# A change to a kernel

A Trainium2 kernel in Tile. Each change is traced through the code before it is run; then its result is given, and at the end why.

## The inputs

From the reference program:

~~~python
D_MODEL = 2048
BATCH = 1
SEQ = 256
DEPTH = 1
FOX_HEADS = 8
FOX_HD = 128
FOX_WIDTH = FOX_HEADS * FOX_HD
Q_BLOCK = 128
MLSTM_HEADS = 4
MLSTM_DQK = 128
MLSTM_DV = 256
MLSTM_QK_WIDTH = MLSTM_HEADS * MLSTM_DQK
MLSTM_V_WIDTH = MLSTM_HEADS * MLSTM_DV
MLSTM_CHUNK = 64
D_FF = 5632
CONV_W = 3
EPS = 1e-6
OFF_FQ = 0
OFF_FK = OFF_FQ + FOX_WIDTH
OFF_FV = OFF_FK + FOX_WIDTH
OFF_FF = OFF_FV + FOX_WIDTH
OFF_MQ = OFF_FF + FOX_HEADS
OFF_MK = OFF_MQ + MLSTM_QK_WIDTH
OFF_MV = OFF_MK + MLSTM_QK_WIDTH
OFF_MO = OFF_MV + MLSTM_V_WIDTH
OFF_MI = OFF_MO + MLSTM_V_WIDTH
OFF_MF = OFF_MI + MLSTM_HEADS
OFF_GA = OFF_MF + MLSTM_HEADS
OFF_GM = OFF_GA + D_MODEL
D_IN = OFF_GM + D_MODEL
kernel_name = "hybrid_fox_mlstm_convffn"
_drawn_inputs = setup_inputs
def setup_inputs(seed: int = 0) -> dict:
    key = jax.random.key(seed)
    ks = jax.random.split(key, 20)
    nrm = lambda k, shape, s: jax.random.normal(k, shape, jnp.float32) * s
    L = DEPTH
    return {
        "x": nrm(ks[0], (BATCH, SEQ, D_MODEL), 1.0),
        "norm1_g": 1.0 + nrm(ks[1], (L, D_MODEL), 0.1),
        "w_in": nrm(ks[2], (L, D_MODEL, D_IN), D_MODEL ** -0.5),
        "fox_f_bias": jnp.linspace(1.0, 4.0, FOX_HEADS, dtype=jnp.float32)[None] + nrm(ks[3], (L, FOX_HEADS), 0.1),
        "q_norm_g": 1.0 + nrm(ks[4], (L, FOX_HD), 0.1),
        "k_norm_g": 1.0 + nrm(ks[5], (L, FOX_HD), 0.1),
        "m_i_bias": nrm(ks[6], (L, MLSTM_HEADS), 0.1),
        "m_f_bias": jnp.linspace(3.0, 6.0, MLSTM_HEADS, dtype=jnp.float32)[None] + nrm(ks[7], (L, MLSTM_HEADS), 0.1),
        "m_norm_g": 1.0 + nrm(ks[8], (L, MLSTM_HEADS, MLSTM_DV), 0.1),
        "w_proj_a": nrm(ks[9], (L, FOX_WIDTH, D_MODEL), FOX_WIDTH ** -0.5),
        "w_proj_m": nrm(ks[10], (L, MLSTM_V_WIDTH, D_MODEL), MLSTM_V_WIDTH ** -0.5),
        "w_out": nrm(ks[11], (L, D_MODEL, D_MODEL), D_MODEL ** -0.5),
        "norm2_g": 1.0 + nrm(ks[12], (L, D_MODEL), 0.1),
        "w_up": nrm(ks[13], (L, D_MODEL, 2 * D_FF), D_MODEL ** -0.5),
        "conv_w": nrm(ks[14], (L, CONV_W, 2 * D_FF), CONV_W ** -0.5),
        "conv_b": nrm(ks[15], (L, 2 * D_FF), 0.02),
        "w_down": nrm(ks[16], (L, D_FF, D_MODEL), D_FF ** -0.5),
    }
def setup_inputs(seed=0):
    import zlib
    import numpy as np
    out = dict(_drawn_inputs(seed))
    spreads = {}
    factors = {'q_norm_g': 3.284, 'k_norm_g': 2.945, 'm_i_bias': 200.0, 'conv_b': 4.05}
    for name, (base, spread) in spreads.items():
        noise = np.random.default_rng([zlib.crc32(name.encode()), seed]).standard_normal(out[name].shape)
        drawn = base * np.exp(spread * noise) if base else spread * noise
        out[name] = __import__('jax').numpy.asarray(drawn.astype(out[name].dtype))
    for name, factor in factors.items():
        out[name] = (out[name] * factor).astype(out[name].dtype)
    return out
~~~

## The kernel

This version passes the check below. Parts that the changes do not touch are left out, as marked.

~~~python
from contextlib import ExitStack
import numpy as np
import concourse.bass as bass
import concourse.tile as tile
from concourse import mybir
from concourse._compat import with_exitstack
from concourse.masks import make_causal_mask, make_identity, make_upper_triangular
F32 = mybir.dt.float32
F32R = mybir.dt.float32r
BF16 = mybir.dt.bfloat16
AF = mybir.ActivationFunctionType
ALU = mybir.AluOpType
AX = mybir.AxisListType
P = 128
D = 2048
S = 256
KD = D // P
FH, FD = 8, 128
MH, MDK, MDV = 4, 128, 256
FOXW = FH * FD
MW = MH * MDV
DFF = 5632
NF = DFF // P
EPS = 1e-6
BIG = 1e30
NG = 16
MOG = (348, 346, 346)
# ... lines 28 to 37 stand in the diff
    const = ctx.enter_context(tc.tile_pool(name="const", bufs=1))
    wpool = ctx.enter_context(tc.tile_pool(name="wpool", bufs=3))
    big = ctx.enter_context(tc.tile_pool(name="big", bufs=1))
    work = ctx.enter_context(tc.tile_pool(name="work", bufs=2))
    dram = ctx.enter_context(tc.tile_pool(name="dram", bufs=1, space=bass.MemoryType.DRAM))
    psacc = ctx.enter_context(tc.tile_pool(name="psacc", bufs=4, space=bass.MemoryType.PSUM))
    psaux = ctx.enter_context(tc.tile_pool(name="psaux", bufs=4, space=bass.MemoryType.PSUM))
    def acc_tile(name):
        return psacc.tile([P, 512], F32, tag="acc", name=name)
    def aux_tile(name):
# ... lines 48 to 54 stand in the diff
    def small(name, shape, bufs=4):
        return work.tile(shape, F32, tag=f"s_{name}", bufs=bufs, name=name)
# ... lines 57 to 63 stand in the diff
    for i in range(8):
        add_chunk(a["w_mog0"][i], 2 * (MOG[0] + MOG[1]))
    add_b(a["w_mog1"], MOG[2])
    def add_pairs(ap, patterns):
        for i, kind in enumerate("".join(patterns)):
            pieces = ("b", "b21", "t13", "t24") if kind == "S" else ("whole", "whole")
            add_chunk(ap[i], 2048, pieces)
    for name in ("w_fox", "w_mqk", "w_mv"):
        add_b(a[name], 512)
# ... lines 73 to 88 stand in the diff
        nc.sync.dma_start(raws[i][:, c], src[:, c])
    def split_sub(j):
        if j >= len(subs_of) or j in subs:
            return
        i, s, kind = subs_of[j]
        load_chunk(i)
        if j < KD:
            put(hT[j][:, 0, :], hT[j][:, 1, :], xT[j], cst[:, C_G1 + j : C_G1 + j + 1])
        n = 512 if kind == "b21" else chunks[i][1] // 2
        raw, sums = raws[i], s_tiles.get("sums")
        if kind == "whole":
# ... lines 100 to 108 stand in the diff
                raw[:, :512].unsqueeze(1).to_broadcast([P, 2, 512]),
                src.rearrange("p (i c) -> p i c", i=2), ALU.subtract,
            )
        elif kind == "b21":
            src = raw[:, 1536:]
            nc.vector.tensor_tensor(sums[:, 1024:1536], raw[:, 1024:1536], sums[:, :512], ALU.subtract)
        elif kind == "t13":
            src = sums[:, :1024]
            nc.vector.tensor_tensor(sums[:, 1536:], raw[:, 1536:], sums[:, 1024:1536], ALU.subtract)
        else:
            src = sums[:, 1024:]
        wh = wpool.tile([P, 1024], F32R, tag="wh", bufs=3, name=f"wh{j}")
        wl = wpool.tile([P, 1024], F32R, tag="wl", bufs=3, name=f"wl{j}")
        nc.scalar.activation(wh[:, :n], src, AF.Copy)
        nc.vector.tensor_tensor(wl[:, :n], src, wh[:, :n].bitcast(F32), ALU.subtract)
        subs[j] = (wh[:, :n], wl[:, :n])
    state = {"sub": 0}
    def next_sub(ahead=2):
        j = state["sub"]
        state["sub"] = j + 1
        i = subs_of[j][0]
        for c in range(i, i + 3):
            load_chunk(c)
        for q in range(j, j + ahead):
            split_sub(q)
        return subs.pop(j)
    tasks = []
    def run_tasks(n):
        for _ in range(min(n, len(tasks))):
            tasks.pop(0)()
# ... lines 139 to 145 stand in the diff
                out=lo, in0=src, scalar=scale, in1=hi.bitcast(F32), op0=ALU.mult, op1=ALU.subtract
            )
    def operand(name, n=KD):
        ts = [a8(f"{name}{i}", [4, 2, S], F32R) for i in range((n + 3) // 4)]
        return [ts[k // 4][:, k % 4] for k in range(n)], [
# ... lines 151 to 157 stand in the diff
        sv = scratch("sv", [P, n * P])
        s2, s3, s4 = (sv[:, i * P : (i + 1) * P] for i in range(3))
        s1 = sv[:, 3 * P :] if keep else a21
        nc.vector.tensor_tensor(s3, a21, a11, ALU.subtract)
        nc.vector.tensor_tensor(s1, a21, a22, ALU.add)
        nc.vector.tensor_tensor(s2, s1, a11, ALU.subtract)
        nc.vector.tensor_tensor(s4, a12, s2, ALU.subtract)
        put(dst[0], dst[1], sv)
    def mm(out, lhsT, rhs, start, stop):
        nc.tensor.matmul(out, lhsT, rhs, start=start, stop=stop)
    def product_b(outs, act, k, wh, wl, first, last):
        for tok in range(2):
            t = slice(tok * P, (tok + 1) * P)
            for o, w in zip(outs[tok], wh):
                mm(o, act[k][:, 1, t], w, first, False)
            for o, w in zip(outs[tok], wh):
                mm(o, act[k][:, 0, t], w, False, False)
            for o, w in zip(outs[tok], wl):
                mm(o, act[k][:, 0, t], w, False, last)
    def block_b(name, act, n_k, n, k0=0, per_chunk=1, pool=acc_tile):
        outs = [[pool(f"{name}_{tok}")[:, :n]] for tok in range(2)]
        for k in range(0, n_k, 2):
            wh, wl = next_sub()
            for q in range(2):
                ws = slice(q * n, (q + 1) * n)
# ... lines 183 to 186 left out
            if k % 4 == 2:
                run_tasks(per_chunk)
        return [o[0] for o in outs]
    def products_a(z, act, ks, wh, wl, first, last):
        for q, k in enumerate(ks):
            ws = slice(q * P, (q + 1) * P)
            mm(z, wh[:, ws], act[k].rearrange("p l s -> p (l s)"), first and q == 0, False)
            mm(z[:, :S], wl[:, ws], act[k][:, 0, :], False, last and q == len(ks) - 1)
    def half_a(z, act, s, tasks_per_sub=1):
        wh, wl = next_sub()
        products_a(z, act, range(8 * s, 8 * s + 8), wh, wl, s == 0, s == 1)
        run_tasks(tasks_per_sub)
    def block_a(name, act, pool=acc_tile):
        z = pool(name)
        for s in range(2):
            half_a(z, act, s)
        return z
    def s_block(name, pairs, s_ops, pattern, pools, dst, add=True, per_piece=0):
        q = [[pools[0](f"{name}q{tok}{h}") for h in range(2)] for tok in range(2)]
        ps, late, left = {}, [], pattern.count("S")
        n_s = left
        def prod(out, x, w, c, first, last):
            wh, wl = w[0][:, c * 512 : (c + 1) * 512], w[1][:, c * 512 : (c + 1) * 512]
            mm(out, x[1], wh, first, False)
            mm(out, x[0], wh, False, False)
            mm(out, x[0], wl, False, last)
        def piece():
            w = next_sub(3)
            for _ in range(min(2, len(late))):
                late.pop(0)()
            run_tasks(per_piece)
            return w
        def tt(o, x, y):
            late.append(lambda: nc.vector.tensor_tensor(o, x, y, ALU.add))
        for m, kind in enumerate(pattern):
            def op(i, tok):
                t = slice(tok * P, (tok + 1) * P)
                return pairs[m][:, i, 0, t], pairs[m][:, i, 1, t]
            if kind == "p":
                last = m == len(pattern) - 1
                ws = [piece(), piece()] if last else []
                todo = (
                    [(i, tok, h) for h in range(2) for tok in range(2) for i in range(2)] if last
                    else [(i, tok, h) for i in range(2) for h in range(2) for tok in range(2)]
                )
                for i, tok, h in todo:
                    if i == len(ws):
                        ws.append(piece())
                    prod(q[tok][h], op(i, tok), ws[i], 1 - h, m == 0 and i == 0, last and i == 1)
# ... lines 236 to 245 stand in the diff
            w = piece()
            prod(ps[5], s1, w, 0, first, last)
            prod(ps[7], s3, w, 1, first, last)
            w = piece()
            prod(ps[6], s2, w, 0, first, last)
            prod(q[1][0], op(1, 1), w, 1, False, False)
            if not last:
                continue
            c11, c12, c21, c22 = (dst(tok, h) for tok in range(2) for h in range(2))
            u2 = scratch("u2", [P, 512])
            if add:
                u3 = scratch("u3", [P, 512])
                late.append(lambda: nc.scalar.activation(u2, ps[1], AF.Copy))
# ... lines 259 to 266 left out
            else:
                late.append(lambda: nc.scalar.activation(c11, ps[1], AF.Copy))
# ... lines 269 to 272 left out
        for f in late:
            f()
        return q
    def halves_added(z):
        t = scratch("sum", [P, S], tag="u1k", bufs=5)
        nc.scalar.activation(t, z[:, S:], AF.Copy)
        nc.vector.tensor_tensor(t, t, z[:, :S], ALU.add)
        return t
    cst = const.tile([P, CST], F32, name="cst")
    rows = const.tile([P, NG], F32, name="rows")
# ... lines 283 to 289 stand in the diff
        )
        load_chunk(i, 0)
        load_chunk(i, 1)
    for i in range(4):
        load_first(i)
    warm = scratch("warm", [P, 512]).bitcast(BF16)[:, :512]
    nc.vector.memset(warm, 0.0)
    ps_warm = aux_tile("ps_warm")
    for _ in range(9):
        nc.tensor.matmul(ps_warm, warm[:, :P], warm, start=True, stop=True)
    first = small("first", [P, 1], 1)
    nc.vector.memset(first, 0.0)
    nc.scalar.activation(first, first, AF.Square)
    ident = const.tile([P, P], F32, name="ident")
    make_identity(nc, ident)
    identb = const.tile([P, P], BF16, name="identb")
    make_identity(nc, identb)
    upper = const.tile([P, P], F32, name="upper")
    make_upper_triangular(nc, upper)
    ones = const.tile([P, P], F32, name="ones")
    nc.gpsimd.memset(ones, 1.0)
    mhalf = const.tile([P, 8], F32, name="mhalf")
    nc.gpsimd.memset(mhalf, -0.5)
    mask_qk = const.tile([P, P], BF16, name="mask_qk")
    make_causal_mask(nc, mask_qk, mask_val=-BIG)
    mask_st = const.tile([P, P], BF16, name="mask_st")
# ... lines 316 to 320 left out
    sel = const.tile([3 * 32, FH, P], BF16, name="sel")
# ... lines 322 to 325 left out
            pattern=[[-1, FH], [0, P]], channel_multiplier=1,
        )
    nFT = const.tile([3 * 32, S], BF16, name="nFT")
    MT = const.tile([3 * 32, S], BF16, name="MT")
    nc.gpsimd.memset(MT, 0.0)
    def bf16_parts(parts, rest):
        for i, p in enumerate(parts):
            nc.vector.tensor_copy(p, rest)
            if i < 2:
                nc.vector.tensor_tensor(rest, rest, p, ALU.subtract)
# ... lines 336 to 357 stand in the diff
            nc.vector.tensor_scalar_mul(dg[:, tok * P : (tok + 1) * P], ident, r[:, tok : tok + 1])
        ps = aux_tile("ps_rb")
        mm(ps[:, :S], ones, dg, True, True)
        nc.scalar.activation(rb, ps[:, :S], AF.Copy)
    og = a8("og", [2, MW])
    g16 = const.tile([P, 2, NG], F32, name="g16")
    def gate_evac(z, n, at, c0):
        for tok in range(2):
            r = r1[:, tok : tok + 1]
            if c0:
                nc.vector.scalar_tensor_tensor(
                    out=g16[:, tok, :], in0=z[tok][:, :NG], scalar=r, in1=rows, op0=ALU.mult,
# ... lines 370 to 375 stand in the diff
        for i in range(4, 8) if k == 0 else ():
# ... lines 377 to 386 stand in the diff
    gate_evac(z2, MOG[2], MOG[0] + MOG[1] - NG, 0)
    at4 = const.tile([P, 2, MH], F32, name="at4")
    em = const.tile([P, 2, MH], F32, name="em")
    logf = const.tile([P, 2, 12], F32, name="logf")
    Fs = const.tile([P, 2, 12], F32, name="Fs")
    aT, rowM = small("aT", [MH, S], 1), small("rowM", [MH, S], 1)
    def gates_a():
        x = g16[:, :, :12]
        e, u, l, c = (small(n, [P, 2, 12], 1) for n in ("ge", "gu", "gl", "gc"))
        nc.vector.scalar_tensor_tensor(
            out=c, in0=x, scalar=-1.0, in1=x, op0=ALU.mult, op1=ALU.min
# ... lines 398 to 401 left out
        nc.vector.scalar_tensor_tensor(
            out=c, in0=u, scalar=-1.0, in1=e, op0=ALU.add, op1=ALU.subtract
        )
        nc.vector.reciprocal(u, u)
        nc.vector.tensor_tensor(c, c, u, ALU.mult)
        nc.vector.tensor_tensor(l, l, c, ALU.subtract)
        nc.vector.scalar_tensor_tensor(
            out=logf, in0=x, scalar=0.0, in1=l, op0=ALU.min, op1=ALU.subtract
        )
    def gates_b():
        ps = aux_tile("ps_F")
        mm(ps[:, 0:12], upper, logf[:, 0, :], True, True)
        mm(ps[:, 12:24], ones, logf[:, 0, :], True, False)
        mm(ps[:, 12:24], upper, logf[:, 1, :], False, True)
        nc.vector.tensor_copy(Fs.rearrange("p t c -> p (t c)"), ps[:, :24])
        nF, parts = small("nF", [P, 2, FH], 1), small("parts", [P, 2, 3, 32], 1)
        partb = work.tile([P, 3, 2, FH], BF16, tag="partb", bufs=1, name="partb")
# ... lines 419 to 423 left out
        nc.vector.tensor_tensor(at4, g16[:, :, 12:16], Fs[:, :, FH:12], ALU.subtract)
        psn, psa = aux_tile("ps_nF"), aux_tile("ps_a")
        for tok in range(2):
            t = slice(tok * P, (tok + 1) * P)
            mm(psn[: 3 * 32, t], parts[:, tok].rearrange("p i h -> p (i h)"), ident, True, True)
            mm(psa[:MH, t], at4[:, tok, :], ident, True, True)
# ... lines 430 to 432 left out
    def gates_c():
        ps = aux_tile("ps_M")
        for tok in range(2):
            mm(ps[:, tok * MH : (tok + 1) * MH], rowM[:, tok * P : (tok + 1) * P],
               ident[:MH, :MH], True, True)
        bf16_parts([MT[32 * i : 32 * i + MH, :] for i in range(3)], rowM)
        m = small("m", [P, 2, MH], 1)
        nc.vector.tensor_tensor(
            m, Fs[:, :, FH:12], ps[:, : 2 * MH].rearrange("p (t h) -> p t h", h=MH), ALU.add
        )
        nc.scalar.activation(em, m, AF.Exp, scale=-1.0)
    tasks.extend([gates_a, gates_b, gates_c])
    qT, kT, fv = a8("qT", [FH, S]), a8("kT", [FH, S]), a8("fv", [2, FOXW])
    mqkT = a8("mqkT", [2, MH, S])
    mqT, mkT = mqkT[:, 0], mqkT[:, 1]
    mv = big.tile([P, 2, MH, MDV + 2], F32, tag="mv", name="mv")
    nc.gpsimd.memset(mv[:, :, :, MDV:], 1.0)
    def transpose4(src, name):
        ps = aux_tile(name)
        for i in range(4):
            nc.tensor.transpose(ps[:, i * P : (i + 1) * P], src[:, i * P : (i + 1) * P], ident)
        return ps.rearrange("p (i s) -> p i s", i=4)
    def qk_evac(z, dst, b, gcol, scale, name):
        for tok in range(2):
            r = r1[:, tok : tok + 1]
            ss, v, c = (small(n, [P, 4]) for n in ("qss", "qv", "qc"))
            for i in range(4):
                junk = junk_tile(P)
                nc.scalar.activation(
                    junk, z[tok][:, i * P : (i + 1) * P], AF.Square, scale=r,
                    accum_out=ss[:, i : i + 1],
                )
            rsqrt_mean(c, ss, FD, v)
            nc.vector.tensor_scalar_mul(c, c, r)
            qn = scratch("qn", [P, 512])
            nc.vector.tensor_tensor(
                qn.rearrange("p (i d) -> p i d", i=4), z[tok].rearrange("p (i d) -> p i d", i=4),
                c.unsqueeze(2).to_broadcast([P, 4, FD]), ALU.mult,
            )
            def finish(tok=tok, qn=qn):
                ps = transpose4(qn, f"ps_{name}{b}{tok}")
                g = cst[:, gcol : gcol + 1]
                out = dst[:, 4 * b : 4 * b + 4, tok * P : (tok + 1) * P]
                nc.vector.tensor_scalar(out, ps, g, scale, ALU.mult, ALU.mult)
            tasks.append(finish)
    for b in range(2):
        qk_evac(block_b(f"fq{b}", hT, KD, 512), qT, b, C_QG, FD**-0.5, "q")
    for b in range(2):
# ... lines 481 to 513 stand in the diff
        for tok in range(2):
            nc.scalar.activation(
                fv[:, tok, b * 512 : (b + 1) * 512], z[tok], AF.Copy, scale=r1[:, tok : tok + 1]
            )
    am, _ = operand("am")
    live = {}
    def fox0(h):
        ps = aux_tile(f"ps_s{h}")
        for q0, n, o in ((0, P, 0), (P, S, P)):
            out = ps[:, o : o + n]
            mm(out, qT[:, h, q0 : q0 + P], kT[:, h, :n], True, False)
            mm(out, sel[:, h, :], nFT[:, :n], False, False)
            mm(ps[:, o + q0 : o + q0 + P], identb, mask_qk, False, True)
        live["s", h] = ps
    def fox1(h):
        ps = live.pop(("s", h))
        p = scratch("p", [P, 512])
        nm, sm = small("nm", [P, 2]), small("sm", [P, 2])
        for i, sl in enumerate((slice(0, P), slice(P, P + S))):
            nc.vector.tensor_reduce(nm[:, i : i + 1], ps[:, sl], AX.X, ALU.max, negate=True)
            nc.scalar.activation(
                p[:, sl], ps[:, sl], AF.Exp, bias=nm[:, i : i + 1], accum_out=sm[:, i : i + 1]
            )
        nc.vector.reciprocal(sm, sm)
        for i, sl in enumerate((slice(0, P), slice(P, P + S))):
            nc.vector.tensor_scalar_mul(p[:, sl], p[:, sl], sm[:, i : i + 1])
        live["p", h] = p
    def fox2(h):
        p = live.pop(("p", h))
        ps = aux_tile(f"ps_t{h}")
        for i in range(3):
            nc.tensor.transpose(ps[:, i * P : (i + 1) * P], p[:, i * P : (i + 1) * P], ident)
        pT = scratch("pT", [P, 512])
# ... lines 547 to 550 left out
    def fox3(h):
        pT = live.pop(("pT", h))
        ps = aux_tile(f"ps_o{h}")
        e = slice(h * FD, (h + 1) * FD)
        mm(ps[:, :S], fv[:, 0, e], pT[:, :S], True, False)
        mm(ps[:, P:S], fv[:, 1, e], pT[:, S : S + P], False, True)
# ... lines 557 to 563 left out
    for dst, scale, name in ((mqT, MDK**-0.5, "mq"), (mkT, 1.0, "mk")):
# ... lines 565 to 571 left out
        for tok in range(2):
# ... lines 573 to 577 left out
        ps, pm = aux_tile(f"ps_ks{h}"), aux_tile(f"ps_km{h}")
# ... lines 579 to 584 left out
        ps, pm = live.pop(("ks", h))
# ... lines 586 to 600 left out
    def ml3(h):
        out = live.pop(("n", h))
        dn, ss, v, c = (small(n, [P, 2]) for n in ("dn", "nss", "nv", "nc"))
        mo = scratch("mo", [P, 512])
        for tok in range(2):
# ... lines 606 to 613 left out
        for tok in range(2):
            t = slice(tok, tok + 1)
            junk = junk_tile(MDV)
# ... lines 617 to 621 left out
        for tok in range(2):
# ... lines 623 to 630 left out
        ps = aux_tile(f"ps_mt{h}")
        for tok in range(2):
# ... lines 633 to 641 left out
    tasks.extend([lambda m=m: gate_sums(m) for m in g_sums])
    gates = []
    for b in range(4):
        gt = a8(f"gate{b}", [2, 1024])
        pools = (acc_tile, aux_tile) if b % 2 == 0 else (aux_tile, acc_tile)
        dst = lambda tok, h, gt=gt: gt[:, tok, h * 512 : (h + 1) * 512]
# ... lines 648 to 650 left out
        for h in range(2):
            for tok in range(2):
                v, z = dst(tok, h), q[tok][h]
                if b:
                    nc.vector.tensor_tensor(v, v, z, ALU.add)
                nc.scalar.activation(v, v if b else z, AF.Sigmoid)
        gates.append(gt)
    mT, mT_pairs = operand("mT")
    wo_sums = [m for m, kind in enumerate(WO_PAIRS) if kind == "S"]
    wo_tile = a8("ws", [len(wo_sums), 2, 3 * P], F32R)
    wo_ops = {}
    def merged_pair(m, ms):
        ps = (aux_tile if m < 6 else acc_tile)(f"ps_m{m}")
        for i in range(2):
            for tok in range(2):
                c = (2 * m + i) % 4 * P
                nc.tensor.transpose(
                    ps[:, i * S + tok * P : i * S + (tok + 1) * P], ms[tok][:, c : c + P], ident
                )
        if m not in wo_sums:
            put_pair(mT_pairs[m], ps)
            return
        v = scratch("mv", [P, 512])
        nc.scalar.activation(v, ps, AF.Copy)
        t = wo_tile[:, wo_sums.index(m)]
        put_sums(v, (t[:, 0], t[:, 1]), False)
        put_pair(mT_pairs[m], v)
# ... lines 678 to 680 left out
    for b in range(4):
        if b % 2 == 0:
            mg = a8(f"mg{b}", [2, 2, 512])
        ms = [mg[:, b % 2, tok] for tok in range(2)]
        c = slice(b % 2 * 512, (b % 2 + 1) * 512)
        for g in range(2):
            z = block_b(f"p{g}{b}", am, 8, 512, k0=8 * g)
            for tok in range(2):
                gt = gates[2 * g + b // 2][:, tok, c]
                if g == 0:
                    nc.vector.tensor_tensor(ms[tok], z[tok], gt, ALU.mult)
                else:
                    t = scratch("mt", [P, 512])
                    nc.vector.tensor_tensor(t, z[tok], gt, ALU.mult)
                    nc.vector.tensor_tensor(ms[tok], ms[tok], t, ALU.add)
        tasks.extend([lambda m=m, ms=ms: merged_pair(m, ms) for m in (2 * b, 2 * b + 1)])
    x2 = [a8(f"x2{tok}", [D]) for tok in range(2)]
# ... lines 698 to 716 stand in the diff
        if b == 1:
            late_tasks = list(tasks)
            tasks.clear()
        q = s_block(f"wo{b}", mT_pairs, wo_ops, WO_PAIRS, pools, dst, True, 1 - b)
        if b == 1:
            for f in late_tasks:
                f()
        for h in range(2):
# ... lines 725 to 804 stand in the diff
                nc.vector.tensor_tensor(v, v, q[tok][h], ALU.add)
                c = c0 + h * 512
                nc.sync.dma_start(a["out"][tok * P : (tok + 1) * P, c : c + 512], v)
def _blocks(w, n, kt=4):
    k, cols = w.shape
    w = w.reshape(k // (kt * P), kt, P, cols // n, n).transpose(3, 0, 2, 1, 4)
    return np.ascontiguousarray(w).reshape(-1, P, kt * n)
def _pairs(w):
    k, n = w.shape
    w = w.reshape(k // (2 * P), 2, P, n // 1024, 2, 512)[:, :, :, :, ::-1]
    return np.ascontiguousarray(w.transpose(3, 0, 2, 1, 4, 5)).reshape(-1, P, 2048)
def _layout(i):
    w_in = np.asarray(i["w_in"])[0]
    o = np.cumsum([0, FOXW, FOXW, FOXW, FH, MH * MDK, MH * MDK, MW, MW, MH, MH, D, D])
    part = [w_in[:, o[n] : o[n + 1]] for n in range(12)]
    fq, fk, fv, ff, mq, mk, mv, mo, mi, mf, ga, gm = part
    mog = np.concatenate([ff, mf, mi, mo], axis=1)
# ... lines 822 to 833 stand in the diff
    )
    rows = np.concatenate(
        [np.asarray(i[n]).reshape(1, -1) for n in ("fox_f_bias", "m_f_bias", "m_i_bias")],
        axis=1,
    )
    return {
        "x": x,
        "xT": x.reshape(S, KD, P).transpose(2, 1, 0),
        "cst": cst,
        "rows": rows,
        "w_mog0": _blocks(mog[:, : MOG[0] + MOG[1]], MOG[0] + MOG[1], kt=2),
        "w_mog1": _blocks(mog[:, MOG[0] + MOG[1] :], MOG[2]),
        "w_fox": _blocks(np.concatenate([fq, fk, fv], axis=1), 512),
        "w_mqk": _blocks(np.concatenate([mq, mk], axis=1), P, kt=KD),
        "w_mv": _blocks(mv, 512),
# ... lines 849 to 856 stand in the diff
    from concourse.bass_utils import run_bass_kernel_spmd
    nc = bacc.Bacc("TRN2", target_bir_lowering=False, num_devices=1)
    arrays, aps = {}, {}
    for name, v in _layout(inputs).items():
        v = np.ascontiguousarray(v)
        arrays[f"in_{name}"] = v
        aps[name] = nc.dram_tensor(
            f"in_{name}", v.shape, mybir.dt.from_np(v.dtype), kind="ExternalInput"
        ).ap()
    aps["out"] = nc.dram_tensor("out_y", (S, D), F32, kind="ExternalOutput").ap()
# ... lines 867 to 869 left out
    return np.ascontiguousarray(r.results[0]["out_y"]).reshape(1, S, D)
~~~

## The check

Each version is built for the chip and then run in the instruction-level simulator with its race detector on. The run must end, and the outputs must be finite and agree with the reference within bounds. A version can fail by a data race, a semaphore race, a deadlock, NaN or inf, wrong values, a read of memory that it has not written, or a refusal by the build. The simulator fills memory that was never written with NaN and refuses most reads of bytes that still belong to an earlier tile. Tile gives a tile its slot at its first write; tiles of one tag take their slots in the order in which the code first writes them, while other ready work may be reordered; a deadlock over slots is found when the kernel is built.

## Change 1, to the kernel above

~~~diff
--- before.py
+++ after.py
@@ -28,10 +28,20 @@
 PLAIN = "p" * 8
 G_PAIRS = "pSpSpSpp"
 WO_PAIRS = "pSpSpppp"
+UP_PAIRS = "ppSpSppp"
 Y_PAIRS = "ppp" + "Sp" * 7 + "S" + "pppp"
 N_S = Y_PAIRS.count("S")
+N_OUT = 6
+Y_ORDER = list(range(N_OUT, NF // 2)) + list(range(N_OUT))
+Y_KIND = {m: Y_PAIRS[i] for i, m in enumerate(Y_ORDER)}
+W2K = 6
 C_G1, C_G2, C_QG, C_KG, C_MG, C_CONV = 0, 16, 32, 33, 34, 42
 CST = C_CONV + 2 * NF * 4
+class Lazy:
+    def __init__(self, f):
+        self.f = f
+    def __getitem__(self, i):
+        return self.f(i)
 @with_exitstack
 def trunk(ctx: ExitStack, tc: tile.TileContext, a):
     nc = tc.nc
@@ -48,7 +58,7 @@
         return psaux.tile([P, 512], F32, tag="aux", name=name)
     def a8(name, shape, dtype=F32):
         return big.tile([P, *shape], dtype, tag="a8", bufs=15, name=name)
-    def scratch(name, shape, tag="w2k", bufs=4):
+    def scratch(name, shape, tag="w2k", bufs=W2K):
         return work.tile(shape, F32, tag=tag, bufs=bufs, name=name)
     def junk_tile(n):
         return work.tile([P, 512], BF16, tag="junk", bufs=1, name="junk")[:, :n]
@@ -57,7 +67,7 @@
     chunks, subs_of = [], []
     def add_chunk(ap, n, pieces=("whole", "whole")):
         subs_of.extend((len(chunks), i, kind) for i, kind in enumerate(pieces))
-        chunks.append((ap, n, ap.tensor.name))
+        chunks.append((ap, n))
     def add_b(ap, n):
         for i in range(ap.shape[0]):
             add_chunk(ap[i], 4 * n)
@@ -73,16 +83,14 @@
     add_pairs(a["w_g"], [PLAIN] + [G_PAIRS] * 3)
     add_b(a["w_p"], 512)
     add_pairs(a["w_out"], [WO_PAIRS] * 2)
-    n = len(subs_of)
-    add_b(a["w_up"], 512)
-    subs_of[n + 1], subs_of[n + 2] = subs_of[n + 2], subs_of[n + 1]
+    add_pairs(a["w_up"], [UP_PAIRS] * (NF // 4))
     add_pairs(a["w_dn"], [Y_PAIRS] * 2)
-    raws, subs, s_tiles = {}, {}, {"of": None}
+    raws, subs, s_tiles = {}, {}, {}
     n_chunk = len(chunks)
     def load_chunk(i, part=None):
         if i >= n_chunk or (i in raws and part != 1):
             return
-        src, n, _ = chunks[i]
+        src, n = chunks[i]
         if i not in raws:
             raws[i] = wpool.tile([P, 2048], F32, tag="raw", bufs=3, name=f"raw{i}")
         c = slice(0, n) if part is None else slice(part * n // 2, (part + 1) * n // 2)
@@ -100,9 +108,8 @@
             src = raw[:, s * n : (s + 1) * n]
         elif kind == "b":
             src = raw[:, 512:1536]
-            if s_tiles["of"] != chunks[i][2]:
-                s_tiles["of"] = chunks[i][2]
-                s_tiles["sums"] = a8(f"sums{i}", [2048])
+            if not s_tiles:
+                s_tiles["sums"] = a8("sums", [2048])
             sums = s_tiles["sums"]
             nc.vector.tensor_tensor(
                 sums[:, :1024].rearrange("p (i c) -> p i c", i=2),
@@ -139,7 +146,7 @@
     def put(hi, lo, src, scale=None):
         if scale is None:
             nc.scalar.activation(hi, src, AF.Copy)
-            nc.vector.tensor_tensor(lo, src, hi.bitcast(F32), ALU.subtract)
+            return nc.vector.tensor_tensor(lo, src, hi.bitcast(F32), ALU.subtract)
         else:
             nc.scalar.activation(hi, src, AF.Copy, scale=scale)
             nc.vector.scalar_tensor_tensor(
@@ -151,7 +158,7 @@
             ts[m // 2][:, 2 * (m % 2) : 2 * (m % 2) + 2] for m in range(n // 2)
         ]
     def put_pair(pair, src):
-        put(pair[:, :, 0, :], pair[:, :, 1, :], src.rearrange("p (k s) -> p k s", k=2))
+        return put(pair[:, :, 0, :], pair[:, :, 1, :], src.rearrange("p (k s) -> p k s", k=2))
     def put_sums(src, dst, keep):
         a11, a21, a12, a22 = (src[:, i * P : (i + 1) * P] for i in range(4))
         n = 4 if keep else 3
@@ -236,10 +243,10 @@
                 continue
             first, last = left == n_s, left == 1
             left -= 1
+            s1, s2, s3, s4 = s_ops[m]
+            w = piece()
             if first:
                 ps = {i: pools[1](f"{name}p{i}") for i in (1, 5, 7, 6)}
-            s1, s2, s3, s4 = s_ops[m]
-            w = piece()
             prod(ps[1], op(0, 0), w, 0, first, last)
             prod(q[0][1], s4, w, 1, False, False)
             prod(q[0][0], op(1, 0), piece(), 0, False, False)
@@ -283,7 +290,7 @@
     nc.scalar.dma_start(cst[:, :C_CONV], a["cst"][:, :C_CONV])
     xts = [a8(f"xT{i}", [8, S]) for i in range(2)]
     xT = [xts[k // 8][:, k % 8] for k in range(KD)]
-    hT, _ = operand("hT")
+    hT, hT_pairs = operand("hT")
     def load_first(i):
         nc.sync.dma_start(
             xts[i // 4][:, 2 * (i % 4) : 2 * (i % 4) + 2, :], a["xT"][:, 2 * i : 2 * i + 2, :]
@@ -336,22 +343,14 @@
     def rsqrt_mean(out, ss, n, tmp):
         nc.vector.tensor_scalar(tmp, ss, 1.0 / n, EPS, ALU.mult, ALU.add)
         nc.gpsimd.tensor_tensor(out, tmp, mhalf[:, : out.shape[1]], ALU.pow)
-    sq = const.tile([P, S], F32, name="sq")
     rb = const.tile([P, S], F32, name="rb")
     r1, r2 = const.tile([P, 2], F32, name="r1"), const.tile([P, 2], F32, name="r2")
-    def add_square(x, first):
-        if first:
-            nc.scalar.activation(sq, x, AF.Square)
-            return
-        t = scratch("t2", [P, S], tag="u1k", bufs=5)
-        nc.scalar.activation(t, x, AF.Square)
-        nc.gpsimd.tensor_tensor(sq, sq, t, ALU.add)
-    def norm(r):
-        ps = aux_tile("ps_norm")
-        for tok in range(2):
-            mm(ps[:, tok : tok + 1], sq[:, tok * P : (tok + 1) * P], ones[:, :1], True, True)
-        v = small("v", [P, 2], 1)
-        rsqrt_mean(r, ps[:, :2], D, v)
+    def add_squares(ss, x):
+        nc.scalar.activation(junk_tile(512), x, AF.Square, accum_out=ss)
+    def norm(r, ss, n):
+        t, v = small("ss", [P, 2], 1), small("v", [P, 2], 1)
+        nc.vector.tensor_reduce(t, ss, AX.X, ALU.add)
+        rsqrt_mean(r, t, n, v)
     def as_rows(r):
         dg = scratch("dg", [P, S], tag="u1k", bufs=5)
         for tok in range(2):
@@ -370,6 +369,8 @@
                     op1=ALU.add,
                 )
             nc.scalar.activation(og[:, tok, at : at + n - c0], z[tok][:, c0:n], AF.Sigmoid, scale=r)
+    xt = [a8(f"xt{tok}", [D]) for tok in range(2)]
+    ss1 = const.tile([P, 2, 4], F32, name="ss1")
     z = [[acc_tile(f"mog{c}_{tok}")[:, :n] for c, n in enumerate(MOG[:2])] for tok in range(2)]
     for k in range(KD):
         wh, wl = next_sub()
@@ -377,10 +378,15 @@
             load_first(i)
         cols = [slice(0, MOG[0]), slice(MOG[0], MOG[0] + MOG[1])]
         product_b(z, hT, k, [wh[:, c] for c in cols], [wl[:, c] for c in cols], k == 0, k == KD - 1)
-        add_square(xT[k], k == 0)
+        if k == 2:
+            for tok in range(2):
+                nc.gpsimd.dma_start(xt[tok], a["x"][tok * P : (tok + 1) * P, :])
+        if k >= KD // 2:
+            tok, q = divmod(k - KD // 2, 4)
+            add_squares(ss1[:, tok, q : q + 1], xt[tok][:, q * 512 : (q + 1) * 512])
     nc.gpsimd.dma_start(rows, a["rows"].partition_broadcast(P))
     nc.gpsimd.dma_start(cst[:, C_CONV:], a["cst"][:, C_CONV:])
-    tasks.extend([lambda: norm(r1), lambda: as_rows(r1)])
+    tasks.extend([lambda: norm(r1, ss1, D), lambda: as_rows(r1)])
     z2 = block_b("mog2", hT, KD, MOG[2], pool=aux_tile)
     gate_evac([x[0] for x in z], MOG[0], 0, NG)
     gate_evac([x[1] for x in z], MOG[1], MOG[0] - NG, 0)
@@ -481,33 +487,26 @@
         qk_evac(block_b(f"fk{b}", hT, KD, 512), kT, b, C_KG, 1.0, "k")
     _, hN_pairs = operand("hN")
     g_sums = [m for m, kind in enumerate(G_PAIRS) if kind == "S"]
-    g_ops, hv = {}, {}
-    def load_x(m):
-        if m < KD // 2:
-            hv[m] = scratch("hv", [P, 2, S])
-            nc.gpsimd.dma_start(hv[m], a["xT"][:, 2 * m : 2 * m + 2, :])
+    g_ops = {}
+    def whole(pair):
+        v = scratch("gv", [P, 2, S])
+        nc.vector.tensor_tensor(
+            v, pair[:, :, 0, :].bitcast(F32), pair[:, :, 1, :].bitcast(F32), ALU.add
+        )
+        return v
     def normalised(m):
-        load_x(m + 1)
-        v = hv.pop(m)
-        for i in range(2):
-            c = C_G1 + 2 * m + i
-            nc.vector.scalar_tensor_tensor(
-                out=v[:, i, :], in0=v[:, i, :], scalar=cst[:, c : c + 1], in1=rb, op0=ALU.mult,
-                op1=ALU.mult,
-            )
+        v = whole(hT_pairs[m])
+        nc.vector.tensor_tensor(v, v, rb.unsqueeze(1).to_broadcast([P, 2, S]), ALU.mult)
         put_pair(hN_pairs[m], v.rearrange("p k s -> p (k s)"))
     def gate_sums(m):
         i = g_sums.index(m)
         if i % 2 == 0:
             g_ops["tile"] = a8(f"gs{i}", [2, 2, 512], F32R)
-        t, v = g_ops["tile"][:, i % 2], scratch("gv", [P, 2, S])
-        hi, lo = (hN_pairs[m][:, :, l, :].bitcast(F32) for l in range(2))
-        nc.vector.tensor_tensor(v, hi, lo, ALU.add)
+        t, v = g_ops["tile"][:, i % 2], whole(hN_pairs[m])
         put_sums(v.rearrange("p k s -> p (k s)"), (t[:, 0], t[:, 1]), True)
         g_ops[m] = [
             (t[:, 0, c * P : (c + 1) * P], t[:, 1, c * P : (c + 1) * P]) for c in (3, 0, 1, 2)
         ]
-    tasks.append(lambda: load_x(0))
     tasks.extend([lambda m=m: normalised(m) for m in range(KD // 2)])
     for b in range(2):
         z = block_b(f"fv{b}", hT, KD, 512)
@@ -698,19 +697,46 @@
     xs = dram.tile([P, 2, D], F32, name="xs")
     for tok in range(2):
         nc.gpsimd.dma_start(x2[tok], a["x"][tok * P : (tok + 1) * P, :])
-    h2, _ = operand("h2")
+    _, h2_pairs = operand("h2")
     ss2 = const.tile([P, 2, 4], F32, name="ss2")
-    def transposed(k):
-        ps = (aux_tile if k < KD // 2 else acc_tile)(f"ps_h{k}")
+    up_sums = [m for m, kind in enumerate(UP_PAIRS) if kind == "S"]
+    up_tile = big.tile([P, len(up_sums), 2, 3 * P], F32R, tag="mv", name="us")
+    up_ops = {}
+    rs, rho = const.tile([P, 2], F32, name="rs"), const.tile([P, 2], F32, name="rho")
+    xn = {}
+    def scaled(b):
+        xn[b] = a8(f"xn{b}", [2, 1024])
+        for h in range(2):
+            for tok in range(2):
+                c = slice(b * 1024 + h * 512, b * 1024 + (h + 1) * 512)
+                nc.scalar.activation(
+                    xn[b][:, tok, h * 512 : (h + 1) * 512], x2[tok][:, c], AF.Copy,
+                    scale=rs[:, tok : tok + 1],
+                )
+    def transposed(m):
+        b = m // 4
+        ps = (aux_tile if b == 0 else acc_tile)(f"ps_h{m}")
         for i in range(2):
+            c = (2 * m + i) % 8 * P
             for tok in range(2):
                 nc.tensor.transpose(
-                    ps[:, i * S + tok * P : i * S + (tok + 1) * P],
-                    x2[tok][:, (k + i) * P : (k + i + 1) * P], ident,
+                    ps[:, i * S + tok * P : i * S + (tok + 1) * P], xn[b][:, tok, c : c + P], ident
                 )
+        g2 = [cst[:, C_G2 + 2 * m + i : C_G2 + 2 * m + i + 1] for i in range(2)]
+        if m not in up_sums:
+            for i in range(2):
+                put(h2_pairs[m][:, i, 0], h2_pairs[m][:, i, 1], ps[:, i * S : (i + 1) * S], g2[i])
+            return
+        v = scratch("hv", [P, 512])
         for i in range(2):
-            c = C_G2 + k + i
-            put(h2[k + i][:, 0, :], h2[k + i][:, 1, :], ps[:, i * S : (i + 1) * S], cst[:, c : c + 1])
+            t = slice(i * S, (i + 1) * S)
+            nc.scalar.activation(v[:, t], ps[:, t], AF.Copy, scale=g2[i])
+        t = up_tile[:, up_sums.index(m)]
+        put_sums(v, (t[:, 0], t[:, 1]), False)
+        put_pair(h2_pairs[m], v)
+        up_ops[m] = [(h2_pairs[m][:, 0, 0, P:], h2_pairs[m][:, 0, 1, P:])] + [
+            (t[:, 0, c * P : (c + 1) * P], t[:, 1, c * P : (c + 1) * P]) for c in range(3)
+        ]
     for b in range(2):
         pools = (aux_tile, acc_tile) if b == 0 else (acc_tile, aux_tile)
         dst = lambda tok, h, b=b: x2[tok][:, b * 1024 + h * 512 : b * 1024 + (h + 1) * 512]
@@ -725,80 +751,114 @@
             for tok in range(2):
                 v = dst(tok, h)
                 nc.vector.tensor_tensor(v, v, q[tok][h], ALU.add)
-                junk = junk_tile(512)
-                c = 2 * b + h
-                nc.scalar.activation(junk, v, AF.Square, accum_out=ss2[:, tok, c : c + 1])
+                add_squares(ss2[:, tok, 2 * b + h : 2 * b + h + 1], v)
+        if b == 0:
+            norm(rs, ss2[:, :, :2], D // 2)
+        scaled(b)
         for tok in range(2):
             c = slice(b * 1024, (b + 1) * 1024)
             nc.gpsimd.dma_start(xs[:, tok, c], x2[tok][:, c])
-        tasks.extend([lambda k=k: transposed(k) for k in range(8 * b, 8 * b + 8, 2)])
+        tasks.extend([lambda m=m: transposed(m) for m in range(4 * b, 4 * b + 4)])
     def norm2():
-        ss, v = small("ss", [P, 2], 1), small("v", [P, 2], 1)
-        nc.vector.tensor_reduce(ss, ss2, AX.X, ALU.add)
-        rsqrt_mean(r2, ss, D, v)
-    g_tiles, g_pairs = operand("ghl", NF)
+        t = small("rinv", [P, 2], 1)
+        norm(r2, ss2, D)
+        nc.vector.reciprocal(t, rs)
+        nc.vector.tensor_tensor(rho, r2, t, ALU.mult)
     s_dram = dram.tile([P, N_S * 6 * P], F32R, name="s_dram")
-    ubuf = [const.tile([P, S + 2], F32, name=f"u{i}") for i in range(3)]
-    for u in ubuf:
-        nc.gpsimd.memset(u[:, :2], 0.0)
-    def up_evac(f, z):
-        u = ubuf[f % 3]
-        t = halves_added(z)
-        nc.vector.tensor_tensor(u[:, 2:], t, rb, ALU.mult)
-        w = [cst[:, C_CONV + 4 * f + i : C_CONV + 4 * f + i + 1] for i in range(4)]
-        t = scratch("t", [P, S], tag="u1k", bufs=5)
-        nc.scalar.activation(t, u[:, 2:], AF.Identity, scale=w[2], bias=w[3])
-        for i in (1, 0):
-            nc.vector.scalar_tensor_tensor(
-                out=t, in0=u[:, i : i + S], scalar=w[i], in1=t, op0=ALU.mult, op1=ALU.add
-            )
-        return t
-    ups = [aux_tile(f"up{i}") for i in range(2)]
-    half_a(ups[0], h2, 0, 2)
-    tasks.extend([norm2, lambda: as_rows(r2)])
-    half_a(ups[1], h2, 0, 2)
-    half_a(ups[0], h2, 1)
-    half_a(ups[1], h2, 1)
-    n_s = 0
-    for j in range(NF):
+    g_dram = dram.tile([P, N_OUT, 4 * S], F32R, name="g_dram")
+    g_pairs, us, gvs = {}, {}, {}
+    def as_columns(j, c):
+        ps, at = (aux_tile if j // 4 % 2 == 0 else acc_tile)(f"ps_u{j}"), j % 4 * P
+        for h in range(2):
+            for tok in range(2):
+                nc.tensor.transpose(
+                    ps[:, h * S + tok * P : h * S + (tok + 1) * P],
+                    c[:, tok, h * 512 + at : h * 512 + at + P], ident,
+                )
+        us[j] = work.tile([P, 2, S], F32, tag="u2k", bufs=3, name=f"u{j}")
+        nc.scalar.activation(us[j].rearrange("p h s -> p (h s)"), ps, AF.Copy)
+    def convolved(j):
+        u, out = us.pop(j), []
         for i in range(2):
-            z = ups[i] if j == 0 else block_a(f"up{2 * j + i}", h2, aux_tile)
-            t = up_evac(2 * j + i, z)
-            if i == 0:
-                sg = scratch("sg", [P, S], tag="u1k", bufs=5)
-                nc.scalar.activation(sg, t, AF.Silu)
+            f = 2 * j + i
+            w = [cst[:, C_CONV + 4 * f + q : C_CONV + 4 * f + q + 1] for q in range(4)]
+            t = scratch("t", [P, S], tag="u1k", bufs=5)
+            nc.scalar.activation(t, u[:, i, :], AF.Identity, scale=w[2], bias=w[3])
+            for q in (1, 0):
+                d = 2 - q
+                nc.vector.scalar_tensor_tensor(
+                    out=t[:, d:], in0=u[:, i, : S - d], scalar=w[q], in1=t[:, d:], op0=ALU.mult,
+                    op1=ALU.add,
+                )
+            out.append(t)
+        sg = scratch("sg", [P, S], tag="u1k", bufs=5)
+        nc.scalar.activation(sg, out[0], AF.Silu)
+        m = j // 2
         if j % 2 == 0:
-            gv = scratch("gv", [P, 512])
-        nc.vector.tensor_tensor(gv[:, (j % 2) * S : (j % 2 + 1) * S], sg, t, ALU.mult)
+            gvs[m] = scratch("gv", [P, 512])
+        gv = gvs[m]
+        nc.vector.tensor_tensor(gv[:, (j % 2) * S : (j % 2 + 1) * S], sg, out[1], ALU.mult)
         if j % 2 == 0:
-            continue
-        m = j // 2
-        if Y_PAIRS[m] == "S":
-            se = big.tile([P, 2, 3 * P], F32R, tag="mv", name=f"se{m}")
-            put_sums(gv, (se[:, 0], se[:, 1]), False)
+            return
+        if m % 2 == 0:
+            gvs["tile"] = a8(f"ghl{m}", [4, 2, S], F32R)
+        g_pairs[m] = gvs["tile"][:, 2 * (m % 2) : 2 * (m % 2) + 2]
+        if Y_KIND[m] == "S":
+            n = [q for q in Y_ORDER if Y_KIND[q] == "S"].index(m) * 6 * P
+            se = [work.tile([P, 3 * P], F32R, tag="w2k", bufs=W2K, name=f"se{m}_{l}") for l in range(2)]
+            put_sums(gv, se, False)
+            for l in range(2):
+                nc.gpsimd.dma_start(s_dram[:, n + l * 3 * P : n + (l + 1) * 3 * P], se[l])
+        put_pair(g_pairs[m], gv)
+        if m < N_OUT:
             nc.gpsimd.dma_start(
-                s_dram[:, n_s * 6 * P : (n_s + 1) * 6 * P], se.rearrange("p l c -> p (l c)")
-            )
-            n_s += 1
-        put_pair(g_pairs[m], gv)
+                g_dram[:, m], g_pairs[m].rearrange("p k l s -> p (k l s)")
+            )
+    nop = [lambda: None]
+    first_tasks = list(tasks)
+    tasks.clear()
+    tasks.extend(nop * 4 + first_tasks + [norm2])
+    for b in range(NF // 4):
+        pools = (aux_tile, acc_tile) if b % 2 == 0 else (acc_tile, aux_tile)
+        c = a8(f"c{b}", [2, 1024])
+        dst = lambda tok, h, c=c: c[:, tok, h * 512 : (h + 1) * 512]
+        q = s_block(f"up{b}", h2_pairs, up_ops, UP_PAIRS, pools, dst, False, 2)
+        run_tasks(len(tasks))
+        for h in range(2):
+            for tok in range(2):
+                v = dst(tok, h)
+                nc.vector.tensor_tensor(v, v, q[tok][h], ALU.add)
+                nc.scalar.activation(v, v, AF.Copy, scale=rho[:, tok : tok + 1])
+        ts, es = [
+            [lambda j=j, f=f, c=c: f(j, c) if c is not None else f(j) for j in range(4 * b, 4 * b + 4)]
+            for f, c in ((as_columns, c), (convolved, None))
+        ]
+        tasks.extend(nop * 4 + [ts[0]] + nop + [ts[1], es[0], ts[2], ts[3]] + nop + [es[1]])
+        tasks.extend(nop + [es[2]] + nop + [es[3]])
+    for m in range(N_OUT):
+        if m % 2 == 0:
+            t = a8(f"gback{m}", [2, 4 * S], F32R)
+        nc.gpsimd.dma_start(t[:, m % 2], g_dram[:, m])
+        g_pairs[m] = t[:, m % 2].rearrange("p (k l s) -> p k l s", k=2, l=2)
     blocks = []
     for i in range(N_S * 6 // 16):
         t = a8(f"s_ops{i}", [16 * P], F32R)
         nc.gpsimd.dma_start(t, s_dram[:, i * 16 * P : (i + 1) * 16 * P])
         blocks += [t[:, q * P : (q + 1) * P] for q in range(16)]
-    y_ops = {}
-    for i, m in enumerate(m for m, kind in enumerate(Y_PAIRS) if kind == "S"):
-        g = g_pairs[m]
-        y_ops[m] = [(g[:, 0, 0, P:], g[:, 0, 1, P:])] + [
-            (blocks[6 * i + c], blocks[6 * i + 3 + c]) for c in range(3)
+    s_pos = [pos for pos, kind in enumerate(Y_PAIRS) if kind == "S"]
+    def sums_of(pos):
+        g, i = g_pairs[Y_ORDER[pos]], 6 * s_pos.index(pos)
+        return [(g[:, 0, 0, P:], g[:, 0, 1, P:])] + [
+            (blocks[i + c], blocks[i + 3 + c]) for c in range(3)
         ]
+    y_pairs, y_ops = Lazy(lambda pos: g_pairs[Y_ORDER[pos]]), Lazy(sums_of)
     for b in range(2):
         pools = (acc_tile, aux_tile) if b == 0 else (aux_tile, acc_tile)
         xr = big.tile([P, 2, 1024], F32, tag="mv", name=f"xr{b}")
         c0 = b * 1024
         nc.gpsimd.dma_start(xr, xs[:, :, c0 : c0 + 1024])
         dst = lambda tok, h, xr=xr: xr[:, tok, h * 512 : (h + 1) * 512]
-        q = s_block(f"y{b}", g_pairs, y_ops, Y_PAIRS, pools, dst)
+        q = s_block(f"y{b}", y_pairs, y_ops, Y_PAIRS, pools, dst, True, 2)
         for h in range(2):
             for tok in range(2):
                 v = dst(tok, h)
@@ -822,12 +882,12 @@
     x = np.asarray(i["x"])[0]
     kp = lambda v: np.asarray(v).reshape(-1, P).T
     w_up = np.asarray(i["w_up"])[0]
-    halves = lambda w: np.stack(
-        [w[..., :DFF].reshape(*w.shape[:-1], NF, P), w[..., DFF:].reshape(*w.shape[:-1], NF, P)],
-        axis=-2,
-    ).reshape(*w.shape[:-1], 2 * DFF)
+    w_dn = np.asarray(i["w_down"])[0].reshape(NF // 2, 2 * P, D)[Y_ORDER].reshape(DFF, D)
+    def halves(w, n):
+        w = w.reshape(*w.shape[:-1], 2, DFF // n, n).swapaxes(-3, -2)
+        return w.reshape(*w.shape[:-3], 2 * DFF)
     conv = np.concatenate([np.asarray(i["conv_w"])[0], np.asarray(i["conv_b"])], axis=0)
-    conv = halves(conv).reshape(4, 2 * NF, P).transpose(2, 1, 0).reshape(P, -1)
+    conv = halves(conv, P).reshape(4, 2 * NF, P).transpose(2, 1, 0).reshape(P, -1)
     cst = np.concatenate(
         [kp(i["norm1_g"]), kp(i["norm2_g"]), kp(i["q_norm_g"]), kp(i["k_norm_g"]),
          kp(i["m_norm_g"]), conv], axis=1
@@ -849,8 +909,8 @@
         "w_g": _pairs(np.concatenate([ga, gm], axis=1)),
         "w_p": _blocks(np.concatenate([i["w_proj_a"][0], i["w_proj_m"][0]], axis=0), 512),
         "w_out": _pairs(np.asarray(i["w_out"])[0]),
-        "w_up": _blocks(halves(w_up), P, kt=KD),
-        "w_dn": _pairs(np.asarray(i["w_down"])[0]),
+        "w_up": _pairs(halves(w_up, 512)),
+        "w_dn": _pairs(w_dn),
     }
 def kernel(**inputs):
     import concourse.bacc as bacc
~~~

### Trace

1. The hunks, in order.
- Constants: `UP_PAIRS`, `N_OUT = 6`, `Y_ORDER`, `Y_KIND`, `W2K = 6`, class `Lazy`.
- `scratch`: tag "w2k" goes from 4 to 6 slots. `chunks` loses its name field.
- `w_up` becomes pair chunks; a single `sums` tile (a8) serves every stage.
- `put`/`put_pair` return values; `s_block` allocates `ps` after the first `piece()`.
- `sq` goes; `add_squares`, `norm(r, ss, n)`, `xt`, `ss1` come in.
- `normalised` rebuilds x times `norm1_g` from `hT_pairs` instead of loading x.
- Second norm: `rs`, `rho`, `xn`, `scaled`, `transposed(m)`, `up_tile` in tag "mv".
- The up stage: `s_block` into `c{b}`, transposes, a new tag "u2k" with 3 slots, `g_dram`; `ubuf` goes.
- Down stage: `gback`, `Lazy` operands; host layouts reordered.

2. Indices of the new orders. `Y_PAIRS` is 3 + 14 + 1 + 4 = 22 long and `NF // 2` is 22. S positions are 3, 5, 7, 9, 11, 13, 15, 17, so `N_S` is 8. `Y_ORDER` puts pairs 6 to 21 at positions 0 to 15 and pairs 0 to 5 at 16 to 21. Position 17 is pair 1. Its sums go to `s_dram` at index 7 × 768, and `sums_of(17)` uses i = 42, which is block 6 × 7. `w_dn` is permuted by the same `[Y_ORDER]`. These agree.

3. `halves(w_up, 512)` alternates 512 gate and 512 value columns, so for j = 0, half h = 0 of `c` holds gate columns 0 to 127 and h = 1 the matching value columns. `convolved` takes f = 0 and 1 from `halves(conv, P)`. The middle trip j = 21 is b = 5, at = 128, consistent as well. The shortened `t[:, d:]` with `u[:, i, : S - d]` replaces the two zero columns of `ubuf`; nothing reads before column 0.

4. Is the first norm legal on GpSimd? The old one passed `ps[:, :2]` to `rsqrt_mean`, where VectorE reads it into `tmp`. Now `t` is SBUF from `tensor_reduce`. GpSimd reads only `tmp` and `mhalf`, both SBUF, so the engine rule is kept. `ss1` gets all eight columns: k = 8 to 11 for tok 0, 12 to 15 for tok 1.

5. Scaling: `xn` is x2 times `rs`, and `rho = r2 / rs`, so products times `rho` equal x2 · r2. `rs` comes from `ss2[:, :, :2]`, written in trip b = 0 before `norm(rs, ...)`. `norm2` is the last entry of the task list, and `run_tasks(len(tasks))` follows the first up block, before `rho` is read. The writer precedes the reader.

6. Does a8 run out of slots at the end of the up stage? For b = 10: `h2` holds 4, `c9` and `c10` hold 2, `sums` holds 1, and `ghl` tiles for pairs 6 to 21 hold 8. That is 15, the tag's count; the three tiles of pairs 0 to 5 are last read by their DMAs into `g_dram`. Down stage: 8 `ghl`, 3 `gback`, 3 `s_ops`, 1 `sums`, again 15. The count closes without a cycle at these points.

7. Space: tag "w2k" gains 2 × 2048 and "u2k" adds 3 × 2048, 10240 bytes. Removed: `sq` 1024 and three `ubuf` of 258 × 4 = 1032, padded to 1056. Net growth is about 6 KiB, so the total needs to be formed. All pools stay open through the `ExitStack`, and distinct tags do not share slots.
- a8: 15 × 8192 = 122880.
- wpool: raw 3 × 8192, wh 3 × 4096, wl 3 × 4096 = 49152.
- mv: 2 × 4 × 258 × 4 = 8256 (`up_tile` 6144 and `xr` 8192 are smaller).
- w2k: 6 × 2048 = 12288. u1k: 5 × 1024 = 5120. u2k: 6144. junk: 1024.
Subtotal: 204864.

8. Printed const tiles, each rounded to 32 bytes:
- `cst` is 394 columns, 1600; `rows` 64.
- `ident`, `upper`, `ones` 1536; `identb`, `mask_qk`, `mask_st` 768; `mhalf` 32.
- `sel` 8 × 128 × 2 = 2048 (partitions do not reduce it); `nFT`, `MT` 1024.
- `rb` 1024; `r1`, `r2` 64; `g16` 128; `ss1`, `ss2`, `at4`, `em` 128; `logf`, `Fs` 192; `rs`, `rho` 64.
Sum: 8672. The total is now 213536.

9. The small tiles of `work`:
- `aT`, `rowM` 2048; `parts` 768; `ge`, `gu`, `gl`, `gc` 384; `partb` 96; `nF` 64; `m` and `first` 64.
- qss, qv, qc 384; nm, sm 256; dn, nss, nv, nc 512.
- ss, v, rinv 96.
Sum: 4672. Printed total: 218208 bytes, 213.1 KiB.

10. What is the limit? The Trainium skill's SBUF page gives 224 KiB active per partition and about 208 KiB usable once the 16 KiB descriptor scratch is reserved: 212992 bytes. The printed total is 5216 over, and steps 7 and 8 alone are 544 over. Does the same count reject the passing code? Take off 10240 and the 128 bytes of `ss1`, `rs`, `rho`, `rinv`; add `sq` 1024 and `ubuf` 3168: 212032, which is 960 under. So the count agrees with a passing parent that was nearly full, and the growth of 6176 cannot fit. Left-out lines can only add to the sum.

11. Could the largest items be overcounted? `raw`, `wh`, `wl` and a8 carry explicit `bufs` and `[P, ...]` shapes; `W2K` is used both in `scratch` and for `se`, so that tag has one count, 6. "u2k" appears only in `as_columns` with `bufs=3`, and no existing tag lends it space. The overflow stands.

12. Weighing: indices, scaling and a8 counts close. The space overflow is met while slots are laid out, before any instruction runs, on every schedule. The remaining doubt is the exact usable size, stated as approximate. The forecast is that the build will refuse the kernel for lack of SBUF space.

Verdict before the run: the build refuses it (chance of passing: 21 in 100).

### Result

The version was refused by the build.

~~~text
ValueError: Not enough space for pool "work" with 28.5625 kb per partition, max_allocated=0 in MemoryType.SB. There was 23.3125 kb per partition left
  Pool allocated at kernel.py:51
  line 928, in kernel: trunk(tc, aps)
~~~

## Trying a fix

Steps 7 to 10 found the excess. Their rows for "work" (w2k 12288, u1k 5120, u2k 6144, junk 1024, small tiles 4672) sum to 29248 bytes, the message's 28.5625 kb. Against 23.3125 kb left, 5376 bytes must go; "u2k" holds 6144, and its tiles match those of "w2k".

~~~diff
--- before.py
+++ after.py
@@ -776,5 +776,5 @@
                     c[:, tok, h * 512 + at : h * 512 + at + P], ident,
                 )
-        us[j] = work.tile([P, 2, S], F32, tag="u2k", bufs=3, name=f"u{j}")
+        us[j] = scratch(f"u{j}", [P, 2, S])
         nc.scalar.activation(us[j].rearrange("p h s -> p (h s)"), ps, AF.Copy)
     def convolved(j):
@@ -844,5 +844,9 @@
     for i in range(N_S * 6 // 16):
         t = a8(f"s_ops{i}", [16 * P], F32R)
-        nc.gpsimd.dma_start(t, s_dram[:, i * 16 * P : (i + 1) * 16 * P])
+        load = lambda t=t, i=i: nc.gpsimd.dma_start(t, s_dram[:, i * 16 * P : (i + 1) * 16 * P])
+        if i < 2:
+            load()
+        else:
+            tasks.append(load)
         blocks += [t[:, q * P : (q + 1) * P] for q in range(16)]
     s_pos = [pos for pos, kind in enumerate(Y_PAIRS) if kind == "S"]
~~~

"work" drops to 22.5625 kb and fits. Six "w2k" slots just suffice: during `convolved(4 * b + 1)` two `u` tiles, `gv`, `sv` and both `se` halves are live. The second edit closes a hidden fault: pair 21's sums reach `s_dram` in a task inside block y0, after the code that loaded `s_ops2`. That load now follows as a task before position 13 needs it. Full a8 and unprinted lines remain the risk. Chance of passing: 72 in 100.

The patched version passed the check.

The run confirms that the patched version builds and passes; it was not run on a chip. The patch cures the overflow by sharing slots. The early load of pair 21's sums is mended too, though neither hunk was tested alone. It gives up the separate `u` slots and an earlier start for `s_ops2`. The forecast's "Six "w2k" slots just suffice" is false: `convolved(4 * b + 1)` closes an even pair and makes no sums, and these tasks hold at most four.

## Why change 1 failed

Pools whose lifetimes overlap must fit together in the bytes of one partition. That rule comes from the message; the skill's SBUF page supplies the approximate limit. Before the change, four "w2k" slots and no "u2k" tag kept the sum inside.

The hidden fault, which no run showed, rests on another rule: a load ordered in the code before the write of its bytes cannot receive them.

On a chip. The build refuses this version, so no program exists and nothing reaches a chip.

The trace in hindsight. The forecast was right. Steps 7 to 10 decided it.

Step 10's "5216 over" is 5,376 by the message. The missing 160 lie in left-out lines or the approximate limit, so the parent's "960 under" is nearer 800.

Step 6 is false: at b = 10 "`ghl` tiles for pairs 6 to 21 hold 8" should be 7, as `convolved(40)` to `convolved(43)` wait in `tasks` until `y0`, making that total 14. It therefore missed that `s_ops2`, columns 4,096 to 6,143 of `s_dram`, is loaded before pair 21 writes 4,608 to 5,375. The failing version never ran, so no message showed this early read; the patched version moves the load into a task behind the write.

The message gives only the bytes left for "work", so the exact usable size of step 12 stays open.

To carry over. When a change adds slots or a tag to a nearly full SBUF, add up every pool in bytes, using for each tag `bufs` times its largest tile. When queued tasks still write a DRAM buffer after a loop, check that each reload is coded after the writes of the bytes that it reads.
